# Two transformer layers: three-branch mixers, a dense FFN, an eight-expert FFN

A Trainium2 kernel in raw Bass, and a series of changes to it. Each change is traced through the code, then its result is given.

Each engine runs its own program, and only counted semaphores order them. Sync streams weight slices through a ring of seven slots, Tensor works through the projection, score, transpose and `Y` banks of PSUM, and Scalar and Vector read the results and, with Pool, carry the norms. Layer 0 ends in a dense feed-forward network; layer 1 ends in a loop over `NE` = 8 experts in which Tensor, Scalar and Vector each load the expert's token count and take a variant for 64, 128, 192 or 256 tokens. Inside the loop the two `tr` banks carry 14 items per expert, announced by `ax_full` and given back through `ax_free`, seven per bank. Each expert's output gathers in `Y`, is copied to `yeT` by Scalar and Vector in two halves, is transposed into `yeK`, and is added into `yacc`, which Pool has cleared.

## The inputs

The reference program's inputs, by name, type and shape:

~~~text
x: float32 [1, 256, 1024]
c: float32 [1, 1024]
positions: int32 [1, 256]
w_ada: float32 [2, 2, 1024, 3072]
b_ada: float32 [2, 2, 3072]
g_norm: float32 [2, 4, 1024]
w_in: float32 [2, 1024, 2668]
w_out: float32 [2, 1024, 1024]
lam_q1: float32 [2, 32]
lam_k1: float32 [2, 32]
lam_q2: float32 [2, 32]
lam_k2: float32 [2, 32]
g_diff: float32 [2, 64]
w_conv: float32 [2, 4, 768]
b_conv: float32 [2, 768]
b_igate: float32 [2, 6]
b_fgate: float32 [2, 6]
g_mlstm: float32 [2, 384]
g_q_lat: float32 [2, 192]
g_kv_lat: float32 [2, 128]
w_uq: float32 [2, 192, 576]
w_ukv: float32 [2, 128, 768]
w_gate_d: float32 [1, 1024, 3584]
w_up_d: float32 [1, 1024, 3584]
w_down_d: float32 [1, 3584, 1024]
w_router: float32 [1, 1024, 8]
b_router: float32 [1, 8]
w_gate_e: float32 [1, 8, 1024, 3584]
w_up_e: float32 [1, 8, 1024, 3584]
w_down_e: float32 [1, 8, 3584, 1024]
~~~

## The kernel

This version passes the check below. Parts that the changes do not touch are left out, as marked.

~~~python
from contextlib import ExitStack
import numpy as np
import concourse.bass as bass
from concourse import mybir
F32 = mybir.dt.float32
I32 = mybir.dt.int32
U32 = mybir.dt.uint32
ALU = mybir.AluOpType
ACT = mybir.ActivationFunctionType
AX = mybir.AxisListType
P = 128
T, D, L = 256, 1024, 2
TB = T // P
KD = D // P
CHUNK, EPS = 64, 1e-6
AH, AQ, AV = 4, 32, 64
BH, BD, CW = 6, 64, 4
CH, CQL, CKV, CN, CR, CV = 6, 192, 128, 64, 32, 64
FF, NE = 3584, 8
NEG = -1.0e30
COL_Q, COL_VA, COL_QK, COL_VB, COL_OB, COL_LAT = 0, 512, 768, 1536, 1920, 2304
IN_W = 2668
LATW = IN_W - COL_LAT
LAM0 = [0.8 - 0.6 * float(np.exp(-0.3 * l)) for l in range(L)]
SC_A, SC_B, SC_C = AQ ** -0.5, BD ** -0.5, (CN + CR) ** -0.5
ARENA = 24800
SLOTS, SW = 7, 256
FT = FF // P
STAGES = FT // 2
USES = 3 * STAGES
NVAR = (64, 128, 192, 256)
C_ID, C_TRI, C_CAUS, C_MU, C_MK, C_IOTA, C_ROT, C_FREQ, C_END = 0, 128, 256, 384, 512, 640, 896, 928, 929
TWO_PI = 2.0 * np.pi
# ... lines 34 to 36 left out
PI_LOW = 3.1415925
# ... lines 38 to 54 left out
    def ada(n):
        uses.extend(("ada", n, c) for c in range(3 * D // SW))
    def mixer(l):
        for c, w in W_IN_ORDER:
            uses.append(("in", l, (c, w)))
        ada(2 * l + 1)
        uses.extend(("out", l, c) for c in range(D // SW))
# ... lines 62 to 68 left out
W_IN_ORDER = [(COL_LAT, 256), (COL_LAT + 256, LATW - 256), (COL_Q, 256), (COL_Q + 256, 256), (COL_VA, 256),
              (COL_QK, 256), (COL_QK + 256, 256), (COL_QK + 512, 256), (COL_OB, 256), (COL_OB + 256, 128),
              (COL_VB, 256), (COL_VB + 256, 128)]
N_ADA = 3 * D // SW
IN_ITEM = dict(zip(W_IN_ORDER, ["lat1", "lat1", "a0", "a1", "va", "qk0", "qk1", "qk2", "ob0", "ob1", "vb1", "vb1"]))
PJ_LAYER = ["lat0", "lat1", "a0", "a1", "va", "qk0", "uq0", "uq1", "uq2", "uk0", "uk1", "uk2", "uv0", "uv1",
            "qk1", "qk2", "ob0", "ob1", "vb0", "vb1"]
SC_LAYER = ([("a", u) for u in range(8)] + [("rot", i) for i in range(4)] + [("c", u) for u in range(6)]
            + [(k, h) for h in range(BH) for k in ("w", "s")])
TR_LAYER = (["lx", "lz", "lf", "at0", "at1", "at2", "at3", "ao"] + [f"pt{u}" for u in range(6)]
            + ["gt", "co0", "co1", "bo0", "bo1", "ada", "mt0", "mt1", "mt2", "mt3"])
class Ring:
    def __init__(self, names, n):
        self.at = {name: i for i, name in enumerate(names)}
        assert len(self.at) == len(names)
        self.n = n
    def bank(self, name):
        return self.at[name] % self.n
    def full(self, name):
        return self.at[name] + 1
    def before(self, name):
        return self.at[name] // self.n
# ... lines 91 to 100 left out
def rs_names():
    names = []
    for l in range(L):
        names += [("pre", 2 * l), ("c", l), ("a", l), ("b", l), ("post", 2 * l), ("pre", 2 * l + 1), ("post", 2 * l + 1)]
    return names
def build(nc, ap, out):
# ... lines 107 to 111 left out
    PJ = Ring([(x, l) for l in range(L) for x in PJ_LAYER], 2)
    SC = Ring([(x, l) for l in range(L) for x in SC_LAYER], 4)
    TR = Ring(tr_names(), 2)
    RS = {name: i for i, name in enumerate(rs_names())}
    with ExitStack() as ctx:
        def sb(name, shape, dt=F32):
            return ctx.enter_context(nc.sbuf_tensor(name, shape, dt))
        def ps(name, shape):
            return ctx.enter_context(nc.psum_tensor(name, shape, F32))
        def sem(name):
            return ctx.enter_context(nc.semaphore(name))
        Y = ps("Y", [P, 4, 512])
        PG = ps("PG", [P, 2, 512])
        TRB = ps("TRB", [P, 2, 512])
# ... lines 126 to 175 left out
        def cut(user, *dims):
            n = int(np.prod(dims))
            a = arena[:, top[user]:top[user] + n]
            top[user] += n
            return shaped(a, *dims)
        def shaped(a, *dims):
            if len(dims) == 2:
                a = a.rearrange("p (a b) -> p a b", a=dims[0])
            if len(dims) == 3:
                a = a.rearrange("p (a b c) -> p a b c", a=dims[0], b=dims[1])
            return a
# ... lines 187 to 198 left out
        E = cut("mixer", 4, 2 * T)
# ... lines 200 to 204 left out
        PT = cut("mixer", CH // 2, 6 * P)
# ... lines 206 to 211 left out
        W = shaped(arena[:, conv_at + BH * 3 * P:conv_at + (BH + 2) * 3 * P], 2, 3 * P)
# ... lines 213 to 277 left out
        tr_free = [sem(f"tr_free{i}") for i in range(2)]
        y_full = sem("y_full")
        y_quarter = sem("y_quarter")
        sq_ready = sem("sq_ready")
        mean_ready = sem("mean_ready")
        rstd_ready = sem("rstd_ready")
        diag_ready = sem("diag_ready")
        hx_ready = sem("hx_ready")
# ... lines 286 to 296 left out
        latn_ready = sem("latn_ready")
        kr_ready = sem("kr_ready")
        gate_in = sem("gate_in")
        gate_exp = sem("gate_exp")
# ... lines 301 to 321 left out
        hot_ready = sem("hot_ready")
        ax_full = sem("ax_full")
        ax_free = [sem(f"ax_free{i}") for i in range(2)]
        ye_ready = sem("ye_ready")
        yacc_zero = sem("yacc_zero")
        yacc_ready = sem("yacc_ready")
        out_ready = sem("out_ready")
        out_done = sem("out_done")
        AX_T, AX_F = 14, 7
        def use_wait(eng, u):
            eng.wait_ge(landed[slot_of[u]], 16 * (u // SLOTS + 1))
        def per_bank(n):
            return 4 if n <= P else 2
        def ye(n, k):
            q = per_bank(n)
            return Y[:, k // q, (k % q) * n:(k % q + 1) * n]
        def variants(eng, n, emit):
            with eng.If(n > NVAR[2]):
                emit(NVAR[3])
            with eng.Else():
                with eng.If(n > NVAR[1]):
                    emit(NVAR[2])
                with eng.Else():
                    with eng.If(n > NVAR[0]):
                        emit(NVAR[1])
                    with eng.Else():
                        emit(NVAR[0])
        def ye_half(copy_, n, h):
            if n <= P:
                o = yeT[:, 4 * h:4 * h + 4, 0:n]
                i_ = Y[:, h, 0:4 * n].rearrange("p (k t) -> p k t", k=4)
            elif n == 192:
                o = yeT[:, 4 * h:4 * h + 4, 0:n].rearrange("p (b q) t -> p b q t", b=2)
                i_ = Y[:, 2 * h:2 * h + 2, 0:2 * n].rearrange("p b (q t) -> p b q t", q=2)
            else:
                o = yeT[:, 4 * h:4 * h + 4, 0:n]
                i_ = Yk[:, 4 * h:4 * h + 4, :]
            copy_(o, i_).then_inc(ye_ready, 1)
        def blocks(n):
            return [(j, min(P, n - j * P)) for j in range((n + P - 1) // P)]
        def pj_done(name, l):
            return pj_free[PJ.bank((name, l))], PJ.before((name, l)) + 1
        def sc_done(kind, i, l):
            name = ((kind, i), l)
            return sc_free[SC.bank(name)], SC.before(name) + 1
        def tr_done(*name):
            name = name if len(name) > 1 else name[0]
            return tr_free[TR.bank(name)], TR.before(name) + 1
        tr_before_experts = [TR.before(x) + 1 for x in ("router", "rank")]
# ... lines 371 to 374 left out
        def _(sp):
            w_in, w_out = ap["w_in"], ap["w_out"]
            def cols(w, c, n):
                return w[:, c:c + n].rearrange("(k p) c -> p k c", p=P)
            def rows(w, s):
                return w[s * 2 * P:(s + 1) * 2 * P, :].rearrange("(f p) c -> p f c", p=P)
            def last_reader(kind, a, b):
# ... lines 382 to 387 left out
                if kind == "out":
                    return (y_full, 2 + a) if b == D // SW - 1 else (out_read, (D // SW - 1) * a + b + 1)
                return (down_done if kind == "down" else gu_full), 2 * b + 2
            for u, (kind, a, b) in enumerate(uses):
                if u >= SLOTS:
                    sp.wait_ge(*last_reader(*uses[u - SLOTS]))
                slot = ring[:, slot_of[u], :, :]
                if kind == "ada":
                    src = cols(ap["w_ada"][a // 2, a % 2], b * SW, SW)
                elif kind == "in":
                    src = cols(w_in[a], b[0], b[1])
                    slot = slot[:, :, 0:b[1]]
                elif kind == "out":
                    src = cols(w_out[a], b * SW, SW)
                elif kind == "gate":
                    src = cols(ap["w_gate_d"][0], b * SW, SW)
                elif kind == "up":
                    src = cols(ap["w_up_d"][0], b * SW, SW)
                else:
                    src = rows(ap["w_down_d"][0], b)
                    slot = slot.rearrange("p k c -> p (k c)").rearrange("p (f c) -> p f c", f=2)
# ... lines 409 to 411 left out
            wde = ap["w_down_e"].rearrange("l e f d -> (l e f) d")
            sp.wait_ge(y_full, 3)
            with sp.Fori(0, NE) as e:
                for i in range(USES):
                    s, kind = i // 3, i % 3
                    ps_, pk = (i - SLOTS) % USES // 3, (i - SLOTS) % 3
                    sp.wait_ge(down_done if pk == 2 else gu_full,
                               e * FT + ((FT if i >= SLOTS else 0) + 2 * ps_ + 2))
                    slot = ring[:, slot_of[n_before + i], :, :]
                    if kind < 2:
                        src = (wge, wue)[kind][bass.ds(e * D, D), s * SW:(s + 1) * SW].rearrange("(k p) c -> p k c", p=P)
                    else:
                        src = wde[bass.ds(e * FF + s * 2 * P, 2 * P), :].rearrange("(f p) c -> p f c", p=P)
                        slot = slot.rearrange("p k c -> p (k c)").rearrange("p (f c) -> p f c", f=2)
# ... lines 426 to 428 left out
            sp.wait_ge(out_done, 16)
        @block.tensor
        def _(pe):
            mm = nc.tensor.matmul
            def take_pj(name):
                b = PJ.bank(name)
                if PJ.before(name):
                    pe.wait_ge(pj_free[b], PJ.before(name))
                return pj[b]
            def take_sc(name):
                b = SC.bank(name)
                if SC.before(name):
                    pe.wait_ge(sc_free[b], SC.before(name))
                return sc[b]
            def take_tr(name):
                b = TR.bank(name)
                if TR.before(name):
                    pe.wait_ge(tr_free[b], TR.before(name))
                return tr[b]
            def stats(which, n, q):
                bank = take_tr((which, n))
                for k in range(KD):
                    if k % 2 == 0:
                        pe.wait_ge(sq_ready, 4 * q + k // 2 + 1)
                    for b in range(TB):
                        last = mm(bank[:, b:b + 1], scr[:, k, b * P:(b + 1) * P], ones[:, 0:1],
                                  start=(k == 0 and b == 0), stop=(k == KD - 1), skip_group_check=True)
                last.then_inc(tr_full, 1)
                bank = take_tr(({"st": "r", "pst": "pr"}[which], n))
                pe.wait_ge(diag_ready, q + 1)
                for b in range(TB):
                    last = mm(bank[:, b * P:(b + 1) * P], ones[:, :], diag[:, b, :], start=True, stop=True)
                last.then_inc(tr_full, 1)
            def ada(n):
                bank = take_tr(("ada", n))
                pe.wait_ge(ccol_ready, 1)
                for c in range(N_ADA):
                    u = use_at[("ada", n, c)]
                    use_wait(pe, u)
                    for j in range(2):
                        for k in range(KD):
                            last = mm(bank[:, 2 * c + j:2 * c + j + 1], ring[:, slot_of[u], k, j * P:(j + 1) * P],
                                      ccol[:, k:k + 1], start=(k == 0), stop=(k == KD - 1))
                    last.then_inc(ada_read if c < N_ADA - 1 else tr_full, 1)
            def gu_tile(n, slots, half, tile, e=None):
                bank = PG[:, tile % 2, :]
# ... lines 475 to 480 left out
            def down_tile(n, slot, half, tile, view):
                w = ring[:, slot, :, :].rearrange("p k c -> p (k c)").rearrange("p (f c) -> p f c", f=2)
                q = per_bank(n)
                for k in range(KD):
                    last = mm(view(k), w[:, half, k * P:(k + 1) * P], act[:, tile % 2, 0:n],
                              start=(tile == 0 and k % q == 0), stop=(tile == FT - 1), skip_group_check=True)
                return last
            def mixer(l):
                def slot(name, c):
                    u = use_at[(name, l, c)]
                    use_wait(pe, u)
                    return slot_of[u]
                def fm(bank_part, s, c, m):
                    for k in range(KD):
                        last = mm(bank_part, ring[:, s, k, c:c + m], hT[:, k, :], start=(k == 0), stop=(k == KD - 1))
                    return last
                def tm(bank_part, s, b, m):
                    for k in range(KD):
                        last = mm(bank_part, hT[:, k, b * P:(b + 1) * P], ring[:, s, k, 0:m],
                                  start=(k == 0), stop=(k == KD - 1))
                    return last
                def fm_pair(name, key, n=2):
                    bank = take_pj((name, l))
                    s = slot("in", key)
                    for i in range(n):
                        last = fm(bank[:, i * T:(i + 1) * T], s, i * P, P)
                    last.then_inc(pj_full, 1)
                    return last
# ... lines 509 to 529 left out
                def at(h):
                    bank = take_tr((f"at{h}", l))
                    pe.wait_ge(combined, AH * l + h + 1)
                    for i in range(3):
                        last = nc.tensor.transpose(bank[:, i * P:(i + 1) * P], aA[:, h % 2, i * P:(i + 1) * P], ident)
                    last.then_inc(tr_full, 1)
# ... lines 536 to 561 left out
                pe.wait_ge(latn_ready, l + 1)
                pe.wait_ge(kr_ready, l + 1)
                for i in range(2):
                    for b in range(TB):
# ... lines 566 to 700 left out
                for i in range(4):
# ... lines 702 to 704 left out
                    for j in range(2):
                        for b in range(TB):
                            f = 2 * i + j
                            last = nc.tensor.transpose(bank[:, j * T + b * P:j * T + (b + 1) * P],
                                                       tok[:, b, f * P:(f + 1) * P], ident)
                    last.then_inc(tr_full, 1)
                pe.wait_ge(*tr_done("mt2", l))
# ... lines 712 to 716 left out
                for c in range(D // SW):
                    s = slot("out", c)
                    for j in range(2):
                        for k in range(KD):
                            last = mm(Yk[:, 2 * c + j, :], ring[:, s, k, j * P:(j + 1) * P], mixT[:, k, :],
                                      start=(k == 0), stop=(k == KD - 1))
                    last.then_inc(out_read if c < D // SW - 1 else y_full, 1)
            pe.wait_ge(param_in, 16 * n_param)
            pe.wait_ge(const_set, 2)
            for i, (name, m) in enumerate((("param1", 124), ("param2", 112))):
                bank = take_tr(name)
                nc.tensor.transpose(bank[:, 0:m], prow[0:m, i, :], ident[0:m, 0:m]).then_inc(tr_full, 1)
            bank = take_tr("lam")
            pe.wait_ge(lam_prod, 2)
# ... lines 731 to 733 left out
            for k in range(KD):
                for b in range(TB):
                    last = nc.tensor.transpose(Yk[:, k, b * P:(b + 1) * P], tok[:, b, k * P:(k + 1) * P], ident)
            last.then_inc(y_full, 1)
            ada(0)
            stats("st", 0, 0)
# ... lines 740 to 744 left out
            for t in range(FT + 1):
# ... lines 746 to 752 left out
                if t >= 1:
                    s, half = (t - 1) // 2, (t - 1) % 2
                    use_wait(pe, dense[2] + 3 * s)
                    pe.wait_ge(act_ready, t)
                    down_tile(T, slot_of[dense[2] + 3 * s], half, t - 1, lambda k: Yk[:, k, :]).then_inc(down_done, 1)
            ada(2)
            stats("pst", 1, 3)
# ... lines 760 to 770 left out
            for k in range(KD):
                for b in range(TB):
                    last = nc.tensor.transpose(Y[:, 2 * b + k // 4, (k % 4) * P:(k % 4 + 1) * P],
                                               hT[:, k, b * P:(b + 1) * P], ident)
            last.then_inc(y_full, 1)
            bank = take_tr("rank")
            pe.wait_ge(routed, 1)
            mm(bank[:, 0:NE], tri, Mm[:, 0, :], start=True, stop=True)
            mm(bank[:, NE:2 * NE], ones[:, :], Mm[:, 0, :], start=True, stop=False)
            mm(bank[:, NE:2 * NE], tri, Mm[:, 1, :], start=False, stop=True)
            mm(bank[:, 2 * NE:3 * NE], ones[:, :], Mm[:, 0, :], start=True, stop=False)
            mm(bank[:, 2 * NE:3 * NE], ones[:, :], Mm[:, 1, :], start=False, stop=True).then_inc(tr_full, 1)
            pe.wait_ge(htok_ready, 4)
            for b in range(2):
                pe.wait_ge(tr_free[b], tr_before_experts[b])
            with pe.Fori(0, NE) as e:
                n_tok = pe.value_load(cnt[0:1, bass.ds(e, 1)], min_val=0, max_val=T)
                def expert(n):
                    ax = [0]
                    def take():
                        i = ax[0]
                        ax[0] += 1
                        pe.wait_ge(ax_free[i % 2], e * AX_F + i // 2)
                        return tr[i % 2]
                    pe.wait_ge(hot_ready, e * 1 + 1)
                    for i in range(4):
                        bank = take()
                        for j in range(2):
                            k = 2 * i + j
                            for b in range(TB):
                                last = mm(bank[:, j * T:j * T + n], tok[:, b, k * P:(k + 1) * P], oh[:, b, 0:n],
                                          start=(b == 0), stop=(b == TB - 1))
                        last.then_inc(ax_full, 1)
                    for b in range(TB):
                        bank = take()
                        for j, m in blocks(n):
                            last = nc.tensor.transpose(bank[:, j * P:(j + 1) * P], ohg[:, b, j * P:(j + 1) * P], ident)
                        last.then_inc(ax_full, 1)
                    for b in range(2):
                        pe.wait_ge(ax_free[b], e * AX_F + 2)
                    for t in range(FT + 1):
                        if t < FT:
                            s, half = t // 2, t % 2
                            us = [n_before + 3 * s + m for m in range(2)]
                            if half == 0:
                                for u in us:
                                    pe.wait_ge(landed[slot_of[u]], e * (16 * USES // SLOTS) + 16 * (u // SLOTS + 1))
                            pe.wait_ge(act_ready, e * FT + (FT + t - 1))
                            gu_tile(n, [slot_of[u] for u in us], half, t, e).then_inc(gu_full, 1)
                        if t >= 1:
                            s, half = (t - 1) // 2, (t - 1) % 2
                            u = n_before + 3 * s + 2
                            if half == 0:
                                pe.wait_ge(landed[slot_of[u]], e * (16 * USES // SLOTS) + 16 * (u // SLOTS + 1))
                            pe.wait_ge(act_ready, e * FT + (FT + t))
                            down_tile(n, slot_of[u], half, t - 1, lambda k: ye(n, k)).then_inc(down_done, 1)
                    for i in range(4):
                        bank = take()
                        if i == 0:
                            pe.wait_ge(ye_ready, e * 2 + 2)
                        for j, m in blocks(n):
                            for q in range(2):
                                last = nc.tensor.transpose(bank[:, (2 * j + q) * P:(2 * j + q + 1) * P],
                                                           yeT[:, 2 * i + q, j * P:(j + 1) * P], ident)
                        last.then_inc(ax_full, 1)
                    for b in range(2):
                        pe.wait_ge(ax_free[b], e * AX_F + 5)
                    for i in range(4):
                        bank = take()
                        bl = blocks(n)
                        for q in range(2):
                            k = 2 * i + q
                            for j, m in bl:
                                last = mm(bank[:, q * T:(q + 1) * T], yeK[0:m, j, k * P:(k + 1) * P], gPT[0:m, j, :],
                                          start=(j == 0), stop=(j == len(bl) - 1))
                        last.then_inc(ax_full, 1)
                    assert ax[0] == AX_T
                variants(pe, n_tok, expert)
            for b in range(2):
                pe.wait_ge(ax_free[b], NE * AX_F)
            stats("pst", 3, 7)
            pe.wait_ge(x_upd, 4 * KD)
            for k in range(KD):
                for b in range(TB):
                    last = nc.tensor.transpose(Y[:, 2 * b + k // 4, (k % 4) * P:(k % 4 + 1) * P],
                                               xT[:, k, b * P:(b + 1) * P], ident)
            last.then_inc(y_full, 1)
        @block.scalar
        def _(act_e):
            ae = act_e
            def run(out_, in_, func, **kw):
                return nc.scalar.activation(out_, in_, func, **kw)
            def load_latent_weights(l):
                ae.dma_start(wuq[:, 0, :], ap["w_uq"][l, 0:P, :]).then_inc(wl_in, 16)
                ae.dma_start(wuq[0:CQL - P, 1, :], ap["w_uq"][l, P:CQL, :]).then_inc(wl_in, 16)
                ae.dma_start(wukv, ap["w_ukv"][l]).then_inc(wl_in, 16)
            def squares_pre(n):
                for j in range(4):
                    if n == 0:
                        ae.wait_ge(y_quarter, j + 1)
                    else:
                        ae.wait_ge(x_upd, KD * (n - 1) + 2 * j + 2)
                    run(scr[:, 2 * j:2 * j + 2, :], xT[:, 2 * j:2 * j + 2, :], ACT.Square).then_inc(sq_ready, 1)
            def shift(n):
                for k in range(KD):
                    ae.wait_ge(hx_ready, KD * n + k + 1)
                    run(hT[:, k, :], hT[:, k, :], ACT.Identity, bias=mod[:, n, k:k + 1]).then_inc(h_ready, 1)
            def squares_post(n, ready, value):
                ae.wait_ge(ready, value)
                for j in range(4):
                    src = yacc[:, 2 * j:2 * j + 2, :] if n == 3 else Yk[:, 2 * j:2 * j + 2, :]
                    run(scr[:, 2 * j:2 * j + 2, :], src, ACT.Square).then_inc(sq_ready, 1)
                ae.wait_ge(tr_full, TR.full(("pr", n)))
                run(rsb[:, :], tr[TR.bank(("pr", n))][:, 0:T], ACT.Copy).then_inc(tr_free[TR.bank(("pr", n))], 1)
            def mixer(l):
                def pj_item(name):
                    ae.wait_ge(pj_full, PJ.full((name, l)))
                    return pj[PJ.bank((name, l))], pj_free[PJ.bank((name, l))]
                def tr_item(name):
                    ae.wait_ge(tr_full, TR.full((name, l)))
                    return tr[TR.bank((name, l))], tr_free[TR.bank((name, l))]
                def exps(kind, u):
                    i = u if kind == "a" else 8 + u
                    ae.wait_ge(negmax, 14 * l + i + 1)
                    if kind == "a" and u >= 4:
# ... lines 896 to 915 left out
                def raw_pair(i):
                    bank, free = pj_item(f"qk{i}")
                    run(raw[:, 2 * i:2 * i + 2, CW - 1:], bank.rearrange("p (a t) -> p a t", a=2), ACT.Copy).then_inc(free, 1)
# ... lines 919 to 935 left out
                def at(h):
                    bank, free = tr_item(f"at{h}")
                    run(aT[:, h, :], bank[:, 0:3 * P], ACT.Copy).then_inc(free, 1)
# ... lines 939 to 956 left out
                def pt(u):
                    p, b = u // 2, u % 2
                    bank, free = tr_item(f"pt{u}")
                    o, n = 2 * b * P, 2 * (b + 1) * P
                    run(PT[:, p, o:o + n], bank[:, 0:n], ACT.Copy).then_inc(free, 1)
# ... lines 962 to 997 left out
            run(lam_e[:, :, :], tr[TR.bank("lam")][:, 0:2 * L].rearrange("p (a l) -> p a l", a=2),
                ACT.Exp).then_inc(tr_free[TR.bank("lam")], 1)
            ae.wait_ge(y_full, 1)
            for j in range(4):
                run(xT[:, 2 * j:2 * j + 2, :], Yk[:, 2 * j:2 * j + 2, :], ACT.Copy).then_inc(y_quarter, 1)
            squares_pre(0)
            shift(0)
            mixer(0)
            squares_post(0, y_full, 2)
            squares_pre(1)
            shift(1)
# ... lines 1009 to 1015 left out
            squares_pre(2)
            shift(2)
            mixer(1)
            squares_post(2, y_full, 3)
            squares_pre(3)
            shift(3)
            ae.wait_ge(y_full, 4)
            for q in range(4):
                run(tok[:, q // 2, (q % 2) * 512:(q % 2 + 1) * 512], Y[:, q, :], ACT.Copy).then_inc(htok_ready, 1)
            ae.wait_ge(gap_ready, 1)
            run(gt2[:, :, 1], gt2[:, :, 0], ACT.Exp).then_inc(gap_exp, 1)
            ae.wait_ge(*tr_done("rank"))
            ae.wait_ge(yacc_zero, 2)
            with ae.Fori(0, NE) as e:
                n_tok = ae.value_load(cnt[0:1, bass.ds(e, 1)], min_val=0, max_val=T)
                def expert(n):
                    def item(i):
                        ae.wait_ge(ax_full, e * AX_T + (i + 1))
                        return tr[i % 2]
                    for i in (0, 2):
                        bank = item(i)
                        run(mixT[:, 2 * i:2 * i + 2, 0:n], bank.rearrange("p (a t) -> p a t", a=2)[:, :, 0:n],
                            ACT.Copy).then_inc(ax_free[0], 1)
                    bank = item(4)
                    for j, m in blocks(n):
                        last = run(gPT[0:m, j, 0:P], bank[0:m, j * P:(j + 1) * P], ACT.Copy)
                    last.then_inc(ax_free[0], 1)
                    for t in range(FT):
                        ae.wait_ge(gu_full, e * FT + (FT + t + 1))
                        ae.wait_ge(act_ready, e * FT + (FT + t - 1))
                        run(sg[:, t % 2, 0:n], PG[:, t % 2, 0:n], ACT.Silu).then_inc(silu_done, 1)
                    ae.wait_ge(down_done, e * FT + 2 * FT)
                    ye_half(run_copy, n, 0)
                    for i in (6, 8):
                        bank = item(i)
                        for j, m in blocks(n):
                            c = 2 * (i - 6) * P
                            last = run(yeK[0:m, j, c:c + T], bank[0:m, j * T:(j + 1) * T], ACT.Copy)
                        last.then_inc(ax_free[0], 1)
                def run_copy(o, i_):
                    return run(o, i_, ACT.Copy)
                variants(ae, n_tok, expert)
            squares_post(3, yacc_ready, 4 * NE)
            ae.wait_ge(y_full, 5)
            for q in range(4):
                run(tok[:, q // 2, (q % 2) * 512:(q % 2 + 1) * 512], Y[:, q, :], ACT.Copy).then_inc(out_ready, 1)
        @block.vector
        def _(ve):
            V = nc.vector
            steps = [0]
            def mark(ins):
                ins.then_inc(dve_seq, 1)
                steps[0] += 1
                return ins
            def settle():
                ve.wait_ge(dve_seq, steps[0])
            def tr_item(*name):
                name = name if len(name) > 1 else name[0]
                ve.wait_ge(tr_full, TR.full(name))
                return tr[TR.bank(name)], tr_free[TR.bank(name)]
            def root(name):
                ve.wait_ge(rstd_ready, RS[name] + 1)
                return rs[:, RS[name], :]
            def mean(kind, n, q):
                bank, free = tr_item(kind, n)
                name = ({"st": "pre", "pst": "post"}[kind], n)
                V.tensor_scalar(ms[:, RS[name], 0:TB], bank[:, 0:TB], 1.0 / D, EPS, ALU.mult, ALU.add).then_inc(free, 1)
                r = root(name)
                for b in range(TB):
                    last = V.tensor_scalar(diag[:, b, :], ident, r[:, b:b + 1], None, ALU.mult)
                last.then_inc(diag_ready, 1)
            def pre(n):
# ... lines 1088 to 1093 left out
                ve.wait_ge(hx_ready, KD * (n + 1))
                ve.sem_inc(free, 1)
            def post(n):
                mean("pst", n, 2 * n + 1)
                ve.wait_ge(*tr_done("pr", n))
                settle()
                for k in range(KD):
                    src = yacc[:, k, :] if n == 3 else Yk[:, k, :]
                    V.scalar_tensor_tensor(scr[:, k, :], src, gg[:, n, k:k + 1], rsb[:, :],
                                           ALU.mult, ALU.mult).then_inc(upd_ready, 1)
            def ada(n):
                bank, free = tr_item("ada", n)
                V.tensor_tensor(mod[:, n, :], bank[:, 0:24], bada[:, n, :], ALU.add).then_inc(free, 1)
                ve.wait_ge(*tr_done("ada", n))
                l, s = n // 2, 2 * (n % 2)
                mark(V.scalar_tensor_tensor(gs[:, n, :], mod[:, n, KD:2 * KD], 1.0, gn[:, l, s, :], ALU.add, ALU.mult))
                mark(V.tensor_tensor(gg[:, n, :], mod[:, n, 2 * KD:3 * KD], gn[:, l, s + 1, :], ALU.mult))
            def mixer(l):
                def pj_item(name):
                    ve.wait_ge(pj_full, PJ.full((name, l)))
                    return pj[PJ.bank((name, l))], pj_free[PJ.bank((name, l))]
                def negmaxes(kind, *units):
                    for u in units:
                        name = ((kind, u), l)
                        i, keys = (u if kind == "a" else 8 + u), (u % 2 + 1) * P
                        ve.wait_ge(sc_full, SC.full(name))
                        bank = sc[SC.bank(name)].rearrange("p (a t) -> p a t", a=2)
                        V.tensor_reduce(nm[:, i, :], bank[:, :, 0:keys], AX.X, ALU.max, negate=True).then_inc(negmax, 1)
# ... lines 1122 to 1144 left out
                for b in range(TB):
                    ve.wait_ge(*pj_done(f"lat{b}", l))
                V.tensor_scalar(ms[:, RS[("c", l)], 0:4], ss[:, :], EPS, None, ALU.add).then_inc(mean_ready, 1)
                bank, free = pj_item("a1")
                V.tensor_copy(qkA[:, 2:4, :], bank.rearrange("p (a t) -> p a t", a=2)).then_inc(free, 1)
# ... lines 1150 to 1168 left out
                V.scalar_tensor_tensor(g_n[0:BH, :], g_f[0:BH, :], -1.0, g_f[0:BH, :], ALU.mult,
                                       ALU.min).then_inc(gate_in, 1)
                negmaxes("a", 0, 1)
                for p in range(3):
# ... lines 1173 to 1180 left out
                G = slice(0, BH)
# ... lines 1182 to 1197 left out
                R = slice(CN, CN + CR)
# ... lines 1199 to 1230 left out
                settle()
                V.tensor_scalar(ms[:, RS[("a", l)], 0:8], red[:, 0:8], 1.0 / AV, EPS, ALU.mult, ALU.add).then_inc(mean_ready, 1)
                negmaxes("c", 4)
                r = root(("a", l))[:, 0:8].rearrange("p (b h o) -> p b h o", b=TB, o=1).to_broadcast([P, TB, AH, AV])
# ... lines 1235 to 1237 left out
                def pt(u):
                    p, b = u // 2, u % 2
                    bank, free = tr_item(f"pt{u}", l)
                    o, n = 2 * b * P, 2 * (b + 1) * P
                    V.tensor_copy(PT[:, p, o:o + n], bank[:, 0:n]).then_inc(free, 1)
# ... lines 1243 to 1281 left out
                settle()
                V.tensor_scalar(ms[:, RS[("b", l)], 0:12], red[:, :], 1.0 / BD, EPS, ALU.mult, ALU.add).then_inc(mean_ready, 1)
                r = root(("b", l)).rearrange("p (b h o) -> p b h o", b=TB, o=1).to_broadcast([P, TB, BH, BD])
                V.tensor_tensor(tok[:, :, AH * AV:AH * AV + BH * BD].rearrange("p b (h d) -> p b h d", h=BH),
# ... lines 1286 to 1306 left out
            R = slice(CN, CN + CR)
# ... lines 1308 to 1320 left out
            def wrap(x):
                mark(V.tensor_scalar(w_, x, PI_LOW, -TWO_PI, ALU.is_gt, ALU.mult))
                settle()
                mark(V.tensor_tensor(x, x, w_, ALU.add))
                settle()
# ... lines 1326 to 1328 left out
            wrap(c_)
            V.tensor_scalar(s_, ang, -PI_LOW, PI_LOW, ALU.max, ALU.min).then_inc(rope_in, 1)
            V.tensor_scalar(c_, c_, -PI_LOW, PI_LOW, ALU.max, ALU.min).then_inc(rope_in, 1)
            ve.wait_ge(*tr_done("lam"))
            for l in range(L):
# ... lines 1334 to 1381 left out
            for b in range(TB):
                mark(V.tensor_scalar(Gm[:, b, :], oh1[:, b, :], gt2[:, b, 0:1], None, ALU.mult))
            settle()
            for b in range(TB):
                mark(V.scalar_tensor_tensor(Gm[:, b, :], oh2[:, b, :], gt2[:, b, 3:4], Gm[:, b, :], ALU.mult, ALU.add))
            V.tensor_tensor(Mm, oh1, oh2, ALU.add).then_inc(routed, 1)
            bank, free = tr_item("rank")
            V.tensor_copy(pos, bank[:, 0:TB * NE].rearrange("p (b e) -> p b e", b=TB))
            V.tensor_copy(cnt[:, :], bank[:, 2 * NE:3 * NE]).then_inc(free, 1)
            ve.wait_ge(*tr_done("rank"))
            settle()
            ve.wait_ge(routed, 1)
            ve.wait_ge(yacc_zero, 2)
            with ve.Fori(0, NE) as e:
                n_tok = ve.value_load(cnt[0:1, bass.ds(e, 1)], min_val=0, max_val=T)
                for b in range(TB):
                    V.tensor_scalar(oh[:, b, :], iota, pos[:, b, bass.ds(e, 1)], Mm[:, b, bass.ds(e, 1)],
                                    ALU.is_equal, ALU.mult)
                    last = V.tensor_scalar(ohg[:, b, :], iota, pos[:, b, bass.ds(e, 1)], Gm[:, b, bass.ds(e, 1)],
                                           ALU.is_equal, ALU.mult)
                last.then_inc(hot_ready, 1)
                def copy(o, i_):
                    return V.tensor_copy(o, i_)
                def expert(n):
                    def item(i):
                        ve.wait_ge(ax_full, e * AX_T + (i + 1))
                        return tr[i % 2]
                    for i in (1, 3):
                        bank = item(i)
                        V.tensor_copy(mixT[:, 2 * i:2 * i + 2, 0:n],
                                      bank.rearrange("p (a t) -> p a t", a=2)[:, :, 0:n]).then_inc(ax_free[1], 1)
                    bank = item(5)
                    for j, m in blocks(n):
                        last = V.tensor_copy(gPT[0:m, j, P:2 * P], bank[0:m, j * P:(j + 1) * P])
                    last.then_inc(ax_free[1], 1)
                    for t in range(FT):
                        ve.wait_ge(silu_done, e * FT + (FT + t + 1))
                        ve.wait_ge(down_done, e * FT + (FT + t - 1))
                        V.tensor_tensor(act[:, t % 2, 0:n], PG[:, t % 2, T:T + n], sg[:, t % 2, 0:n],
                                        ALU.mult).then_inc(act_ready, 1)
                    ve.wait_ge(down_done, e * FT + 2 * FT)
                    ye_half(copy, n, 1)
                    for i in (7, 9):
                        bank = item(i)
                        for j, m in blocks(n):
                            c = 2 * (i - 6) * P
                            last = V.tensor_copy(yeK[0:m, j, c:c + T], bank[0:m, j * T:(j + 1) * T])
                        last.then_inc(ax_free[1], 1)
                    for i in range(10, 14):
                        bank = item(i)
                        o = yacc[:, 2 * (i - 10):2 * (i - 10) + 2, :]
                        V.tensor_tensor(o, o, bank.rearrange("p (a t) -> p a t", a=2), ALU.add).then_inc(ax_free[i % 2], 1)
                variants(ve, n_tok, expert)
            for b in range(2):
                ve.wait_ge(ax_free[b], NE * AX_F)
            ve.sem_inc(yacc_ready, 4 * NE)
            post(3)
        @block.gpsimd
        def _(po):
            G = nc.gpsimd
            def roots(name, n):
                G.tensor_tensor(rs[:, RS[name], 0:n], ms[:, RS[name], 0:n], half[:, 0:n], ALU.pow).then_inc(rstd_ready, 1)
            def norm_roots(kind, n):
                po.wait_ge(*tr_done({"pre": "st", "post": "pst"}[kind], n))
                roots((kind, n), TB)
            def update(n):
                for k in range(KD):
                    po.wait_ge(upd_ready, KD * n + k + 1)
                    G.tensor_tensor(xT[:, k, :], xT[:, k, :], scr[:, k, :], ALU.add).then_inc(x_upd, 1)
            def mixer(l):
                for b in range(TB):
                    po.wait_ge(*pj_done(f"lat{b}", l))
                G.tensor_copy(latn[:, :, 320:352], lat[:, :, LATW - CR:LATW]).then_inc(kr_ready, 1)
                po.wait_ge(mean_ready, 3 * l + 1)
                po.wait_ge(kr_ready, l + 1)
                roots(("c", l), 4)
                R = slice(CN, CN + CR)
                cs = cos[R, :].rearrange("p (o t) -> p o t", o=1)
                po.wait_ge(*pj_done("uq1", l))
                po.wait_ge(*pj_done("uq2", l))
                po.wait_ge(rope_set, 2)
                po.wait_ge(rstd_ready, RS[("c", l)] + 1)
                G.tensor_tensor(qcos[R, 0:CH, :], qall[R, :, :], cs.to_broadcast([CR, CH, T]), ALU.mult).then_inc(qcos_ready, 1)
                G.tensor_tensor(qcos[R, CH, :], zT[R, :], cos[R, :], ALU.mult).then_inc(qcos_ready, 1)
                po.wait_ge(*sc_done("rot", 3, l))
                po.wait_ge(qcos_ready, 2 * (l + 1))
                G.tensor_copy(kall[R, :, :], kro[R, :].rearrange("p (o t) -> p o t", o=1).to_broadcast([CR, CH, T])).then_inc(rope_done, 1)
                po.wait_ge(obt_tanh, l + 1)
                po.wait_ge(rope_done, l + 1)
                G.tensor_scalar(obt, obt, 1.0, 0.5, ALU.add, ALU.mult).then_inc(obt_ready, 1)
                po.wait_ge(mean_ready, 3 * l + 2)
                roots(("a", l), 8)
                po.wait_ge(mean_ready, 3 * l + 3)
                roots(("b", l), 12)
            G.memset(ones[:, :], 1.0).then_inc(const_set, 1)
            G.memset(half[:, :], -0.5).then_inc(const_set, 1)
            po.wait_ge(const_set, 2)
            for l in range(L):
                norm_roots("pre", 2 * l)
# ... lines 1481 to 1484 left out
                if l == 1:
                    G.memset(yacc, 0.0).then_inc(yacc_zero, 1)
                    G.memset(yeT, 0.0).then_inc(yacc_zero, 1)
                norm_roots("post", 2 * l + 1)
                update(2 * l + 1)
_INS = ["x", "c", "positions", "w_ada", "b_ada", "g_norm", "w_in", "w_out", "lam_q1", "lam_k1", "lam_q2", "lam_k2",
        "g_diff", "w_conv", "b_conv", "b_igate", "b_fgate", "g_mlstm", "g_q_lat", "g_kv_lat", "w_uq", "w_ukv",
        "w_gate_d", "w_up_d", "w_down_d", "w_router", "b_router", "w_gate_e", "w_up_e", "w_down_e"]
def kernel(**inputs):
# ... lines 1494 to 1497 left out
    for name in _INS + ["consts"]:
        a = const_table() if name == "consts" else np.ascontiguousarray(inputs[name])
        arrays[f"in_{name}"] = a
        aps[name] = nc.dram_tensor(f"in_{name}", a.shape, mybir.dt.from_np(a.dtype), kind="ExternalInput").ap()
    result = nc.dram_tensor("result", (1, T, D), F32, kind="ExternalOutput").ap()
# ... lines 1503 to 1506 left out
~~~

## The check

Each version is built for the chip and then run in the instruction-level simulator with its race detector on. The run must end, and the outputs must be finite and agree with the reference within bounds. A version can fail by a data race (a PSUM bank conflict among them), a semaphore race, a deadlock, NaN or inf, wrong values, a read of memory that it has not written, or a refusal by the build. The simulator fills memory that was never written with NaN and refuses most reads of bytes that still belong to an earlier tile.

## Change 1, to the kernel above

~~~diff
--- before.py
+++ after.py
@@ -1453,14 +1453,12 @@
                     po.wait_ge(*pj_done(f"lat{b}", l))
                 G.tensor_copy(latn[:, :, 320:352], lat[:, :, LATW - CR:LATW]).then_inc(kr_ready, 1)
                 po.wait_ge(mean_ready, 3 * l + 1)
-                po.wait_ge(kr_ready, l + 1)
                 roots(("c", l), 4)
                 R = slice(CN, CN + CR)
                 cs = cos[R, :].rearrange("p (o t) -> p o t", o=1)
                 po.wait_ge(*pj_done("uq1", l))
                 po.wait_ge(*pj_done("uq2", l))
                 po.wait_ge(rope_set, 2)
-                po.wait_ge(rstd_ready, RS[("c", l)] + 1)
                 G.tensor_tensor(qcos[R, 0:CH, :], qall[R, :, :], cs.to_broadcast([CR, CH, T]), ALU.mult).then_inc(qcos_ready, 1)
                 G.tensor_tensor(qcos[R, CH, :], zT[R, :], cos[R, :], ALU.mult).then_inc(qcos_ready, 1)
                 po.wait_ge(*sc_done("rot", 3, l))
~~~

The change removes two Pool waits in `mixer`: the one on `kr_ready` before `roots(("c", l), 4)`, and the one on `rstd_ready` before the first `qcos` multiply. Two of the things to be checked are whether `roots` and the `qcos` multiplies touch no bytes that the Pool instructions ahead of them write, and whether each count of `kr_ready` and `rstd_ready` still names one finished instruction to its waiters.

Ahead of `roots(("c", l), 4)` in `mixer` Pool runs only `G.tensor_copy(latn[:, :, 320:352], lat[:, :, LATW - CR:LATW])`, which reads `lat` and writes `latn`. `roots` reads `ms` and `half` and writes one row of `rs`; `ms` is covered by `po.wait_ge(mean_ready, 3 * l + 1)` and `half` by `po.wait_ge(const_set, 2)`. The multiplies read `qall`, `zT` and `cos` and write `qcos`. No byte of `latn` or `rs` is among them.

`kr_ready` rises once per layer, so Tensor's `pe.wait_ge(kr_ready, l + 1)` names that layer's copy. `rstd_ready` rises once per `roots`. Between the "c" and "a" calls stands `po.wait_ge(qcos_ready, 2 * (l + 1))`. By the Trainium skill's GPSIMD page each core starts an instruction after its share of the one before, and completion needs all eight cores, so finished multiplies imply a finished "c" root. The "b" call needs `mean_ready` at 3l + 3, which Vector gives after waiting in `root(("a", l))`. Every count keeps one meaning.

Verdict: it passes the check.

Result: the version passed the check.

## Change 2, to the kernel above

~~~diff
--- before.py
+++ after.py
@@ -331,7 +331,7 @@
         def use_wait(eng, u):
             eng.wait_ge(landed[slot_of[u]], 16 * (u // SLOTS + 1))
         def per_bank(n):
-            return 4 if n <= P else 2
+            return min(KD, 512 // n) if n != 192 else 2
         def ye(n, k):
             q = per_bank(n)
             return Y[:, k // q, (k % q) * n:(k % q + 1) * n]
@@ -347,15 +347,12 @@
                     with eng.Else():
                         emit(NVAR[0])
         def ye_half(copy_, n, h):
-            if n <= P:
-                o = yeT[:, 4 * h:4 * h + 4, 0:n]
-                i_ = Y[:, h, 0:4 * n].rearrange("p (k t) -> p k t", k=4)
-            elif n == 192:
+            if n == 192:
                 o = yeT[:, 4 * h:4 * h + 4, 0:n].rearrange("p (b q) t -> p b q t", b=2)
                 i_ = Y[:, 2 * h:2 * h + 2, 0:2 * n].rearrange("p b (q t) -> p b q t", q=2)
             else:
                 o = yeT[:, 4 * h:4 * h + 4, 0:n]
-                i_ = Yk[:, 4 * h:4 * h + 4, :]
+                i_ = Yf[:, 4 * h * n:4 * (h + 1) * n].rearrange("p (k t) -> p k t", k=4)
             copy_(o, i_).then_inc(ye_ready, 1)
         def blocks(n):
             return [(j, min(P, n - j * P)) for j in range((n + P - 1) // P)]
~~~

The change makes `per_bank` return eight for 64 tokens, placing all eight `ye` blocks in one bank, and reads `Y` in `ye_half` through a flat `Yf` slice except at 192. Two things are to be checked: whether the `Yf` slices name exactly the columns that `down_tile` writes through `ye`, and whether Scalar's and Vector's `ye_half` reads never meet in one bank of `Y`.

At 64 tokens `per_bank` gives min(8, 512 // 64) = 8, at 128 it gives 4 and at 256 it gives 2. In these cases `ye` puts block k at flat column k * n, and `Yf[:, 4 * h * n:4 * (h + 1) * n]` covers blocks 4h to 4h + 3. `down_tile` sets `start` on the first block of each bank. The slices match what is written.

A bank holds 512 columns. At 128 tokens the halves are banks 0 and 1, and at 256 they are banks 0–1 and 2–3. At 64 they are columns 0:256 and 256:512 of bank 0. Scalar's `ye_half(run_copy, n, 0)` and Vector's `ye_half(copy, n, 1)` each follow a wait for `down_done` at `e * FT + 2 * FT`, and neither waits for the other. `oh1` and `oh2` make 512 assignments over 8 experts, so some expert has at most 64 tokens and takes this variant. The Trainium skill's PSUM page counts two engines reading one bank and quadrant together as a collision, disjoint columns included. The two reads of `Y` race.

Verdict: it fails with a data race.

Result: the version failed with a data race.

~~~text
PsumBankConflict: PSUM bank conflict (core 0): Activation READ(Y) and the earlier DVE READ(Y) both use PSUM bank 0, partitions 0-31, and nothing orders them: the earlier instruction is DVE instruction #462 and engine Activation is only synchronized with DVE instructions through #461. Two engines may not access one 2048-byte PSUM bank within the same 32-partition quadrant at the same time, reads included and whether or not their bytes overlap (here partitions 0-127 on DVE and 0-127 on Activation): the bank is one single-ported RAM per partition and the hardware does not arbitrate. On trn2 the NEFF runs to completion and NRT reports TRAINIUM_NC_ERROR_TYPE_PSUM_COLLISION (NRT_EXEC_COMPLETED_WITH_ERR, code 1004), a colliding read can return corrupted data and a colliding Activation or DVE write is mostly dropped; measured for every pairing of a PE write, an Activation read or write and a DVE read or write in one block, clean across quadrants and across banks. Order the two with a semaphore wait, or put them on different banks. (neuron-cc's scheduler fences such pairs, in a pass concourse does not run; Tile serializes the accesses to each PSUM bank.)
[cut]
~~~

## Change 3, to the kernel above

~~~diff
--- before.py
+++ after.py
@@ -804,7 +804,7 @@
                     for b in range(TB):
                         bank = take()
                         for j, m in blocks(n):
-                            last = nc.tensor.transpose(bank[:, j * P:(j + 1) * P], ohg[:, b, j * P:(j + 1) * P], ident)
+                            last = nc.tensor.transpose(bank[0:m, j * P:(j + 1) * P], ohg[:, b, j * P:j * P + m], ident)
                         last.then_inc(ax_full, 1)
                     for b in range(2):
                         pe.wait_ge(ax_free[b], e * AX_F + 2)
@@ -830,8 +830,8 @@
                             pe.wait_ge(ye_ready, e * 2 + 2)
                         for j, m in blocks(n):
                             for q in range(2):
-                                last = nc.tensor.transpose(bank[:, (2 * j + q) * P:(2 * j + q + 1) * P],
-                                                           yeT[:, 2 * i + q, j * P:(j + 1) * P], ident)
+                                last = nc.tensor.transpose(bank[0:m, (2 * j + q) * P:(2 * j + q + 1) * P],
+                                                           yeT[:, 2 * i + q, j * P:j * P + m], ident)
                         last.then_inc(ax_full, 1)
                     for b in range(2):
                         pe.wait_ge(ax_free[b], e * AX_F + 5)
~~~

The change limits the Tensor engine's transposes of `ohg` and `yeT` to the `m` tokens of each block, writing `bank[0:m, ...]` instead of all partitions. Two things are to be checked: whether the copies into `gPT` and `yeK` read only the rows and columns so written, and whether each `[0:m]` output matches the shape that the transpose of an `m`-column input against `ident` gives.

For 64, 128, 192 and 256 tokens `blocks(n)` yields blocks with m of 128 or 64. Scalar fills `gPT[0:m, j, 0:P]` and Vector `gPT[0:m, j, P:2 * P]`, both from `bank[0:m, j * P:(j + 1) * P]`, the slice that the `ohg` transpose writes. For `yeT` the two values of q fill columns 256j to 256(j + 1) of rows 0:m, which is the `bank[0:m, j * T:(j + 1) * T]` copied into `yeK`. The last matmuls read only `yeK[0:m, j, k * P:(k + 1) * P]` and `gPT[0:m, j, :]`. Rows from m up hold older data that nothing reads.

The input `ohg[:, b, j * P:j * P + m]` has 128 partitions and m columns. Its transpose has m rows and 128 columns, the shape of the output slice, and the sum runs over 128 partitions, so the full `ident` fits. The `yeT` input has the same shape, and its columns lie within the `0:n` that `ye_half` writes. Later matmuls into these banks cover all partitions and begin with `start`, so no old row is added in.

Verdict: it passes the check.

Result: the version passed the check.

## Change 4, to the kernel above

~~~diff
--- before.py
+++ after.py
@@ -783,6 +783,8 @@
             pe.wait_ge(htok_ready, 4)
             for b in range(2):
                 pe.wait_ge(tr_free[b], tr_before_experts[b])
+            for b in range(2):
+                pe.sem_inc(ax_free[b], AX_F)
             with pe.Fori(0, NE) as e:
                 n_tok = pe.value_load(cnt[0:1, bass.ds(e, 1)], min_val=0, max_val=T)
                 def expert(n):
@@ -790,7 +792,7 @@
                     def take():
                         i = ax[0]
                         ax[0] += 1
-                        pe.wait_ge(ax_free[i % 2], e * AX_F + i // 2)
+                        pe.wait_ge(ax_free[i % 2], e * AX_F + (AX_F + i // 2))
                         return tr[i % 2]
                     pe.wait_ge(hot_ready, e * 1 + 1)
                     for i in range(4):
@@ -807,7 +809,7 @@
                             last = nc.tensor.transpose(bank[:, j * P:(j + 1) * P], ohg[:, b, j * P:(j + 1) * P], ident)
                         last.then_inc(ax_full, 1)
                     for b in range(2):
-                        pe.wait_ge(ax_free[b], e * AX_F + 2)
+                        pe.wait_ge(ax_free[b], e * AX_F + (AX_F + 2))
                     for t in range(FT + 1):
                         if t < FT:
                             s, half = t // 2, t % 2
@@ -834,7 +836,7 @@
                                                            yeT[:, 2 * i + q, j * P:(j + 1) * P], ident)
                         last.then_inc(ax_full, 1)
                     for b in range(2):
-                        pe.wait_ge(ax_free[b], e * AX_F + 5)
+                        pe.wait_ge(ax_free[b], e * AX_F + (AX_F + 5))
                     for i in range(4):
                         bank = take()
                         bl = blocks(n)
@@ -847,7 +849,7 @@
                     assert ax[0] == AX_T
                 variants(pe, n_tok, expert)
             for b in range(2):
-                pe.wait_ge(ax_free[b], NE * AX_F)
+                pe.wait_ge(ax_free[b], (NE + 1) * AX_F)
             stats("pst", 3, 7)
             pe.wait_ge(x_upd, 4 * KD)
             for k in range(KD):
@@ -1433,7 +1435,7 @@
                         V.tensor_tensor(o, o, bank.rearrange("p (a t) -> p a t", a=2), ALU.add).then_inc(ax_free[i % 2], 1)
                 variants(ve, n_tok, expert)
             for b in range(2):
-                ve.wait_ge(ax_free[b], NE * AX_F)
+                ve.wait_ge(ax_free[b], (NE + 1) * AX_F)
             ve.sem_inc(yacc_ready, 4 * NE)
             post(3)
         @block.gpsimd
~~~

The change has the Tensor engine add `AX_F` to both `ax_free` semaphores before the expert loop and raises the printed waits on them by `AX_F`. Two things are to be checked: whether every wait on `ax_free`, on every engine, carries the same offset, and whether the added increments are ordered against the Scalar and Vector increments and the waits that count them.

The printed waits on `ax_free` are five: the one in `take`, the two before the `down_tile` loop and the last matmuls, and one each on Tensor and Vector after the loop. They go from 7e + i // 2, 7e + 2, 7e + 5, 56 and 56 to the same numbers plus 7. Scalar only increments. Per expert each bank is freed 7 times: bank 0 by five Scalar copies and two Vector adds, bank 1 by seven Vector instructions. With the added 7 the total after eight experts is 63, which is `(NE + 1) * AX_F`. Each wait still stands for the same number of frees.

Both `pe.sem_inc(ax_free[b], AX_F)` come before the first `take` in Tensor's program. Scalar and Vector free a bank only after `ax_full` counts its item, and Tensor raises `ax_full` with matmuls behind that first `take`. So the first wait for 7 is met by the added increments alone, with no free mixed in. Every later count is 7 plus finished reads, and Vector raises `yacc_ready` only after all 56 frees of each bank.

Verdict: it passes the check.

Result: the version passed the check.

## Change 5, to the kernel above

~~~diff
--- before.py
+++ after.py
@@ -783,6 +783,8 @@
             pe.wait_ge(htok_ready, 4)
             for b in range(2):
                 pe.wait_ge(tr_free[b], tr_before_experts[b])
+            for b in range(2):
+                pe.sem_inc(ax_free[b], AX_F)
             with pe.Fori(0, NE) as e:
                 n_tok = pe.value_load(cnt[0:1, bass.ds(e, 1)], min_val=0, max_val=T)
                 def expert(n):
~~~

The change has the Tensor engine add `AX_F` to both `ax_free` semaphores before the expert loop and leaves every printed wait on them as it was. Two things are to be checked: whether each `ax_free` wait in `expert` passes only after the readers of that `tr` bank have finished, and whether the waits for `NE * AX_F` pass only after the last accumulation into `yacc`.

Ahead of the loop both `ax_free` semaphores hold 7 although no expert item has been read. In the first trip `take` waits for `i // 2`, which is 6 or less, so all 14 waits pass on the preset alone. Tensor writes item 0 into `tr[0]` and raises `ax_full` to 1, then writes item 1 into `tr[1]`. `take` number 2 asks for one free of `tr[0]`, meant to be Scalar's copy of item 0 into `mixT`. The preset 7 meets it, and Tensor writes item 2 into `tr[0]`. Scalar, let go by `ax_full` at 1, reads `tr[0]` for item 0 with nothing holding item 2 back. By the Trainium skill's PSUM page, a Tensor write and a Scalar read of one bank and quadrant at once are a collision, and the read can return wrong data.

The waits for `NE * AX_F` = 56 are met by 7 plus 49 frees, seven experts' worth. Vector can then raise `yacc_ready` with the last adds into `yacc` unfinished. That second fault lies after the loop, so the bank conflict in the first trip comes first.

Verdict: it fails with a data race.

Result: the version failed with a data race.

~~~text
PsumBankConflict: PSUM bank conflict (core 0): Activation READ(TRB) and the earlier PE WRITE(TRB) both use PSUM bank 6, partitions 0-31, and nothing orders them: the earlier instruction is PE instruction #2577 and engine Activation is only synchronized with PE instructions through #2570. Two engines may not access one 2048-byte PSUM bank within the same 32-partition quadrant at the same time, reads included and whether or not their bytes overlap (here partitions 0-127 on PE and 0-127 on Activation): the bank is one single-ported RAM per partition and the hardware does not arbitrate. On trn2 the NEFF runs to completion and NRT reports TRAINIUM_NC_ERROR_TYPE_PSUM_COLLISION (NRT_EXEC_COMPLETED_WITH_ERR, code 1004), a colliding read can return corrupted data and a colliding Activation or DVE write is mostly dropped; measured for every pairing of a PE write, an Activation read or write and a DVE read or write in one block, clean across quadrants and across banks. Order the two with a semaphore wait, or put them on different banks. (neuron-cc's scheduler fences such pairs, in a pass concourse does not run; Tile serializes the accesses to each PSUM bank.)
[cut]
~~~
